# A change to a kernel

A Trainium2 kernel in raw Bass. Each change is traced through the code before it is run; then its result is given, and at the end why.

## The inputs

From the reference program:

~~~python
D_MODEL = 1024
BATCH = 1
SEQ = 1024
DEPTH = 2
DEC_BATCH = 1
DEC_SEQ = 64
PAST_LEN = 512
CHUNK = 64
WIDTH_A = 512
WIDTH_B = 512
MIX_WIDTH = WIDTH_A + WIDTH_B
SSM_GROUP_CH = 16
SSM_GROUPS = WIDTH_A // SSM_GROUP_CH
SSM_STATE = 64
POOL_WINDOWS = (2, 4, 8, 16)
POOL_GROUPS = len(POOL_WINDOWS)
POOL_GROUP_CH = WIDTH_B // POOL_GROUPS
POOL_HIST = max(POOL_WINDOWS) - 1
D_FF = 4 * D_MODEL
RMS_EPS = 1e-5
DT_MIN = 1e-3
DT_MAX = 1e-1
kernel_name = "s5_pool_hybrid_stream_step"
_drawn_inputs = setup_inputs
def setup_inputs(seed: int = 0) -> dict:
    key = jax.random.key(seed)
    ks = jax.random.split(key, 24)
    f32 = jnp.float32
    nrm = lambda k, s, sc: jax.random.normal(k, s, f32) * sc
    n_idx = jnp.arange(SSM_STATE, dtype=f32)
    lam_re = -0.5 + 0.01 * jax.random.normal(ks[5], (DEPTH, SSM_GROUPS, SSM_STATE), f32)
    lam_im = math.pi * n_idx[None, None, :] + 0.01 * jax.random.normal(ks[6], (DEPTH, SSM_GROUPS, SSM_STATE), f32)
    log_dt = jax.random.uniform(ks[7], (DEPTH, SSM_GROUPS), f32, math.log(DT_MIN), math.log(DT_MAX))
    return {
        "x_prompt": nrm(ks[0], (BATCH, SEQ, D_MODEL), 1.0),
        "x_sample": nrm(ks[1], (DEC_BATCH, DEC_SEQ, D_MODEL), 1.0),
        "state_ssm_re": nrm(ks[2], (DEPTH, DEC_BATCH, SSM_GROUPS, SSM_STATE), 0.1),
        "state_ssm_im": nrm(ks[3], (DEPTH, DEC_BATCH, SSM_GROUPS, SSM_STATE), 0.1),
        "state_pool": nrm(ks[4], (DEPTH, DEC_BATCH, POOL_HIST, WIDTH_B), 1.0),
        "g_mix": 1.0 + nrm(ks[8], (DEPTH, D_MODEL), 0.02),
        "g_ffn": 1.0 + nrm(ks[9], (DEPTH, D_MODEL), 0.02),
        "w_in": nrm(ks[10], (DEPTH, D_MODEL, MIX_WIDTH), D_MODEL ** -0.5),
        "ssm_lambda_re": lam_re,
        "ssm_lambda_im": lam_im,
        "ssm_log_dt": log_dt,
        "ssm_b_re": nrm(ks[11], (DEPTH, SSM_GROUPS, SSM_STATE, SSM_GROUP_CH), (2 * SSM_GROUP_CH) ** -0.5),
        "ssm_b_im": nrm(ks[12], (DEPTH, SSM_GROUPS, SSM_STATE, SSM_GROUP_CH), (2 * SSM_GROUP_CH) ** -0.5),
        "ssm_c_re": nrm(ks[13], (DEPTH, SSM_GROUPS, SSM_GROUP_CH, SSM_STATE), (2 * SSM_STATE) ** -0.5),
        "ssm_c_im": nrm(ks[14], (DEPTH, SSM_GROUPS, SSM_GROUP_CH, SSM_STATE), (2 * SSM_STATE) ** -0.5),
        "ssm_d": nrm(ks[15], (DEPTH, WIDTH_A), 1.0),
        "w_glu": nrm(ks[16], (DEPTH, WIDTH_A, WIDTH_A), WIDTH_A ** -0.5),
        "w_pool": nrm(ks[17], (DEPTH, POOL_GROUPS, POOL_GROUP_CH, POOL_GROUP_CH), POOL_GROUP_CH ** -0.5),
        "pool_scale": 1.0 + nrm(ks[18], (DEPTH, WIDTH_B), 0.05),
        "w_out": nrm(ks[19], (DEPTH, MIX_WIDTH, D_MODEL), MIX_WIDTH ** -0.5),
        "w_ff1": nrm(ks[20], (DEPTH, D_MODEL, D_FF), D_MODEL ** -0.5),
        "w_ff2": nrm(ks[21], (DEPTH, D_FF, D_MODEL), D_FF ** -0.5),
        "g_final": 1.0 + nrm(ks[22], (D_MODEL,), 0.02),
    }
def setup_inputs(seed=0):
    import zlib
    import numpy as np
    out = dict(_drawn_inputs(seed))
    spreads = {}
    factors = {'ssm_lambda_re': 3.14, 'ssm_c_re': 3.127, 'ssm_c_im': 3.169, 'g_final': 2.815}
    for name, (base, spread) in spreads.items():
        noise = np.random.default_rng([zlib.crc32(name.encode()), seed]).standard_normal(out[name].shape)
        drawn = base * np.exp(spread * noise) if base else spread * noise
        out[name] = __import__('jax').numpy.asarray(drawn.astype(out[name].dtype))
    for name, factor in factors.items():
        out[name] = (out[name] * factor).astype(out[name].dtype)
    return out
~~~

## The kernel

This version passes the check below. Parts that the changes do not touch are left out, as marked.

~~~python
from contextlib import ExitStack
import numpy as np
import concourse.bass as bass
from concourse import mybir
F32 = mybir.dt.float32
F32R = mybir.dt.float32r
ALU = mybir.AluOpType
ACT = mybir.ActivationFunctionType
P = 128
DM = 1024
LAYERS = 2
SEQ, DSEQ = 1024, 64
BLK = 8
JP, JS = SEQ // BLK, DSEQ // BLK
J = JP + JS
JW = J + 1
T = BLK * J
TB = -(-T // 128)
KD = DM // P
KA = 4
DFF = 4 * DM
GROUPS, CH, ST = 32, 16, 64
GP = GROUPS // 2
# ... lines 24 to 35 left out
C_BRE = C_M + NM * GP
C_BIM, C_CRE, C_CIM = C_BRE + 256, C_BRE + 512, C_BRE + 768
C_ID = C_BRE + 1024
# ... lines 39 to 42 left out
D_D, D_INIT, ND = 0, 32, 64
# ... lines 44 to 89 left out
def hybrid_trunk(nc, x_in, w_blocks, w_pool, prep_in, gain0, layer_in, dstate_in,
# ... lines 91 to 97 left out
    k_dram = nc.dram_tensor("k_dram", (LAYERS, CH, GROUPS, 240), F32, kind="Internal").ap()
    SM = small_numbers()
    with ExitStack() as ctx:
        base = ((nc.sbuf_base + 31) // 32) * 32
        words = (nc.sbuf_usable_end - base) // 4
        def at(name, offset, shape, dt=F32):
            assert offset + int(np.prod(shape[1:])) <= words, name
            return nc.alloc_sbuf_tensor_at(name, list(shape), dt, offset=base + 4 * offset)
        def sem(name):
            return ctx.enter_context(nc.semaphore(name))
# ... lines 108 to 119 left out
        H = KD * T
# ... lines 121 to 126 left out
        G = 3 * H
# ... lines 128 to 131 left out
        ya = at("y_a", G + 4352, [P, KA, T])
        yah = at("y_a_high", G, [P, KA, T], F32R)
        yal = at("y_a_low", G + 4352, [P, KA, T], F32R)
        E = G + 4352 + GP * 2 * JW
        rot = at("rotations", E, [P, 2, 2, GP // 2, J])
        bt_all = at("drive_weights", E + 4352, [P, GP, 2, P])
# ... lines 138 to 143 stand in the diff
            def __init__(self, l):
                o = E + (4352, 0)[l]
                def here(name, shape):
                    nonlocal o
                    o += int(np.prod(shape[1:]))
                    return at(f"{name}_{l}", o - int(np.prod(shape[1:])), shape)
                self.pp = here("prep_in", [P, C_HIST])
                self.pwr = here("power_re", [P, NM, GP])
                self.pwi = here("power_im", [P, NM, GP])
                self.bbr = here("bbar_re", [P, GP, CH])
# ... lines 154 to 167 stand in the diff
                    z = o
                    self.rot = at("rotations_1", o, [P, 2, 2, GP // 2, J])
                    self.rot_tmp = at("rot_products_1", o + 4352, [P, 2, 512])
                    self.bt = here("bt_stage", [P, 4, 2, P])
# ... lines 172 to 178 stand in the diff
                    for i, n in enumerate(("mag", "phase", "turns", "reduced", "sine")))
                self.q = at(f"prep_small_{l}", z + 1360, [P, 12, GP])
        R = E + 8704
# ... lines 182 to 186 left out
        A = R + 6144
# ... lines 188 to 191 left out
        S = A + 3264
# ... lines 193 to 197 left out
        dd = at("d_and_init", S + 184, [P, ND])
        by_token = at("rstd_by_token", G + 4352 + TB * P, [P, TB])
        diag = at("rstd_diagonal", G + 4352, [P, TB * P])
        prep_of = [Prep(l) for l in range(LAYERS)]
        ps = [ctx.enter_context(nc.psum_tensor(f"tile{i}", [P, 3, 512], F32)) for i in range(2)]
        sm = [ctx.enter_context(nc.psum_tensor(f"small{i}", [P, 512], F32)) for i in range(2)]
# ... lines 204 to 208 left out
        small_done = sem("small_done")
        small_free = sem("small_free")
# ... lines 211 to 225 left out
        bc_in = sem("bc_in")
        dd_in = sem("dd_in")
# ... lines 228 to 231 left out
        tables_made = sem("tables_made")
        prep_a = sem("prep_a")
        x_quart = sem("x_quart")
# ... lines 235 to 240 stand in the diff
        bt_in = sem("bt_in")
        cy_out = sem("cy_out")
        k_out = sem("k_out")
# ... lines 244 to 283 left out
        class Steps:
            def __init__(self, eng, semaphore):
                self.eng, self.sem, self.n = eng, semaphore, 0
            def __call__(self, ins):
                ins.then_inc(self.sem, 1)
                self.n += 1
            def wait(self):
                if self.n:
                    self.eng.wait_ge(self.sem, self.n)
# ... lines 293 to 301 left out
        def last_tile(i):
            c, m = divmod(i, KD)
            a, b = CHUNKS[c]
            return c, m, slice(a * J, b * J), ps[i % 6 // 3][:, i % 3, 0:(b - a) * J]
        def folded(slot, half):
            return slot.rearrange("p (n k m) -> p k n m", n=2, k=KA)[:, 2 * half:2 * half + 2]
        def no_gaps(k):
# ... lines 309 to 314 stand in the diff
            def fetch(b):
                l, n = divmod(b, NB)
                if b > 1:
                    sp.wait_ge(wlo_made, b - 1)
                cc, n = divmod(n - B_FF, 8)
                if cc < 0 or n < KA:
                    src = w_blocks[b if cc < 0 else l * NB + B_FF + 16 * (cc // 2) + KA * (cc % 2) + n]
                    sp.dma_start(raw[:, b % 2, :], src).then_inc(raw_landed[b % 2], 16)
# ... lines 323 to 328 left out
            def store_u(l, q):
                if l == 0 and q < 2:
                    sp.wait_ge(ua_made, q + 1)
# ... lines 332 to 352 left out
            for l in range(LAYERS):
                LB, LT = l * NB, l * NT
                for b in range(2, B_FF + 2):
# ... lines 356 to 358 left out
                    if b == 3:
# ... lines 360 to 365 left out
                        sp.dma_start(wp[:, :, :].rearrange("p k d -> p (k d)"), w_pool[l]).then_inc(wp_in, 16)
                        sp.dma_start(ident[:, :], prep_in[l, :, C_ID:C_ID + P]).then_inc(wp_in, 16)
                    if 4 <= b < 8:
                        turn_u(l, b - 4)
                    if b == B_WOB + 2:
                        for m in range(6):
                            if m in (0, 2, 3):
                                sp.wait_ge(dlo_made, KA * l + (2, 0, 3, 4)[m])
                            sp.dma_start(x[:, m, :], (x_in, x_hist)[l][m]).then_inc(x_back[m], 16)
                for b in range(B_FF + 2, NB + 2):
                    if LB + b < LAYERS * NB:
                        fetch(LB + b)
                    if l == 0 and b == B_FF + 2:
                        sp.wait_ge(zlo_made, KA)
                        sp.wait_ge(st_v, 4)
                        load_prep(1)
                    if l == 0 and b == B_FF + 8 * 7 + 3:
# ... lines 383 to 389 stand in the diff
                a, b = CHUNKS[c]
                for m in range(0, KD, n):
                    sp.wait_ge(y_made, KD * c + m + n)
                    sp.dma_start(y_out[m:m + n, :, a * J:b * J].rearrange("m p t -> p m t"),
                                 x[:, m:m + n, a * J:b * J]).then_inc(y_out_s, 16)
        @block.tensor
        def _(pe):
            def products(tile, slot, col, k, xh, xl, first, last):
                for n, (wt, xt) in enumerate(((whi, xh), (whi, xl), (wlo, xh))):
                    lhs = wt[:, slot, col * P:(col + 1) * P]
                    for c, (a, b) in enumerate(CHUNKS):
                        mm = pe.matmul(ps[tile][:, c, 0:(b - a) * J], lhs, xt[:, k, a * J:b * J],
                                       start=(first and n == 0), stop=(last and n == 2))
                return mm
            def product(tile, slot, col0, n_k, xh, xl, ready=None, backwards=False):
                order = list(range(n_k))[::-1] if backwards else list(range(n_k))
                for k in order:
                    if ready:
                        ready(k)
                    mm = products(tile, slot, col0 + k, k, xh, xl, k == order[0], k == order[-1])
# ... lines 410 to 426 left out
            def token_sums():
                out = small_at(SM["token sums"])
                pe.wait_ge(first_added, KD - 1)
                for i in range(TB):
                    n = min(P, T - P * i)
                    mm = pe.matmul(out[0:n, i:i + 1], rms[:, P * i:P * i + n], ones[:, 0:1], start=True, stop=True)
# ... lines 433 to 439 left out
            def turns(l, q):
                d = prep_of[l]
                pe.wait_ge(x_quart, l * 4 + q + 1)
                for ri in range(2):
                    out = small_at(SM["turn", l, q, ri])
                    for g in range(4):
                        mm = pe.transpose(out[:, g * P:(g + 1) * P],
                                          d.xq[:, ri, g, :, :].rearrange("p t c -> p (t c)"),
                                          d.pp[:, C_ID:C_ID + P])
                    mm.then_inc(small_done, 1)
            def kernels(l, q):
# ... lines 451 to 461 stand in the diff
                                mm.then_inc(small_done, 1)
            def drives(l, q):
                pe.wait_ge(ublk_in[q], 16 * BLK * (l + 1))
                if l == 0:
                    pe.wait_ge(small_free, SM["turn", 0, q, 1] + 1 + 2)
                elif q == 0:
                    pe.wait_ge(bt_in, 16)
                for g in range(4):
# ... lines 470 to 472 left out
                    for ri in range(2):
                        for gl in range(2):
                            mm = pe.matmul(out[ST * gl:ST * gl + ST, ri * J:(ri + 1) * J],
# ... lines 476 to 479 left out
            for l in range(LAYERS):
                LB, LT = l * NB, l * NT
                def mixes():
                    pe.wait_ge(wp_in, 32 * (l + 1))
                    out = small_at(SM["mix", l])
                    for k in range(KA):
                        mm = pe.transpose(out[:, k * P:(k + 1) * P], wp[:, k, :], ident[:, :])
                    mm.then_inc(small_done, 1)
                def fold(i):
# ... lines 489 to 492 left out
                    for half in range(2):
                        out = small_at(SM["fold", l, i, half])
                        for k in range(2):
                            mm = pe.matmul(out[:, k * 2 * P:(k + 1) * 2 * P], wp[:, 2 * half + k, :],
                                           folded(raw[:, b % 2, :], half)[:, k], start=True, stop=True)
                        mm.then_inc(small_done, 1)
                def first_tiles():
# ... lines 500 to 502 left out
                    for k in range(KD):
                        pe.wait_ge(h_made, k + 1)
                        mm = products(0, 0, k, k, hhi, hlo, k == 0, k == KD - 1)
                        if k == KD - 1:
                            mm.then_inc(tile_done, 1)
# ... lines 508 to 515 left out
                for t in range(0 if l else 2, KD):
                    tile_at(LT + t)
                    block_at(LB + t)
# ... lines 519 to 525 stand in the diff
                            sum_part(2 * l, 0)
                            sum_part(2 * l, 1)
# ... lines 528 to 550 left out
                def wob(n):
                    half_tile(B_WOB, T_WOB, n, dhi, dlo)
# ... lines 553 to 564 left out
                def carry(q):
# ... lines 566 to 569 left out
                    for u in range(4 * q, 4 * q + 4, 2):
# ... lines 571 to 576 left out
                        for i in range(2):
                            for ri in range(2):
                                for gl in range(2):
                                    rows = slice(ST * gl, ST * gl + ST)
                                    mm = pe.matmul(sm[gl][:, i * J:(i + 1) * J], cy[rows, u + i, ri, :],
                                                   w[rows, u + i, ri, 0:J], start=False, stop=(i == 1 and ri == 1))
                                    if i == 1 and ri == 1:
                                        mm.then_inc(carry_done, 1)
                if l == 0:
# ... lines 586 to 588 left out
                    wob(2)
                    wob(3)
                    carry(0)
                    wob(4)
                    pe.wait_ge(carry_free, 4)
# ... lines 594 to 602 stand in the diff
                    first_wobs_end()
# ... lines 604 to 606 left out
                    wob(2)
# ... lines 608 to 674 left out
            def last_products(i, ks):
                _, m, cols, out = last_tile(i)
                wh, wl = w_parts(ff_block(1, NC - 1, KA + m // 2))
                for k in ks:
                    lhs = slice((KA * (m % 2) + k) * P, (KA * (m % 2) + k + 1) * P)
                    for n, (wt, xt) in enumerate(((wh, ghi), (wh, glo), (wl, ghi))):
                        mm = pe.matmul(out, wt[:, lhs], xt[:, k, cols],
# ... lines 682 to 696 left out
            for i in range(4, 3 * KD):
                if i >= 6:
                    pe.wait_ge(last_free, i - 5)
# ... lines 700 to 706 stand in the diff
        def _(act):
            act.sem_inc(small_free, 2)
            def split_hi(b):
                act.wait_ge(raw_landed[b % 2], 16 * (b // 2 + 1))
                act.activation(w_parts(b)[0], raw[:, b % 2, :], ACT.Copy).then_inc(whi_made, 1)
            def fold_out(l, i):
                b = l * NB + B_WOB + i
                for half in range(2):
                    n = SM["fold", l, i, half]
                    act.wait_ge(small_done, n + 1)
                    act.activation(folded(raw[:, b % 2, :], half),
                                   sm[n % 2][:, :].rearrange("p (k n m) -> p k n m", k=2, n=2),
                                   ACT.Copy).then_inc(small_free, 1)
                act.wait_ge(small_free, n + 1 + 2)
# ... lines 721 to 752 left out
            def spread_out():
                for c, (a, b) in enumerate(CHUNKS):
                    n = SM["spread", c]
                    act.wait_ge(small_done, n + 1)
                    act.activation(rms[:, a * J:b * J], sm[n % 2][:, 0:(b - a) * J], ACT.Copy).then_inc(small_free, 1)
            def turns(l, q):
                d = prep_of[l]
                if l == 0 and q:
                    act.wait_ge(small_done, SM["drive", 0, 4 * q - 1] + 1)
# ... lines 762 to 766 left out
                for ri in range(2):
                    n = SM["turn", l, q, ri]
                    act.wait_ge(small_done, n + 1)
                    act.activation(d.bt[:, :, ri, :], sm[n % 2][:, :].rearrange("p (g n) -> p g n", n=P),
                                   ACT.Copy).then_inc(small_free, 1)
# ... lines 772 to 785 stand in the diff
                    act.wait_ge(small_done, n + 1)
                    act.activation(w[:, g, :, 0:J], sm[n % 2][:, 0:2 * J].rearrange("p (r j) -> p r j", j=J),
                                   ACT.Copy).then_inc(small_free, 1)
            def mixes(l):
                act.wait_ge(lp_in, 16 * (l + 1))
                n = SM["mix", l]
# ... lines 792 to 796 left out
                act.sem_inc(small_free, 1)
                act.sem_inc(mix_made, 1)
            def decays(l, q):
                if l * 4 + q:
                    act.wait_ge(scan_v, l * 4 + q)
                act.wait_ge(tables_made, l + 1)
# ... lines 803 to 814 left out
            def sines(l):
                d = prep_of[l]
                act.wait_ge(angles_made, l + 1)
                act.activation(d.mag[:, :, :], d.mag[:, :, :], ACT.Exp).then_inc(prep_a, 1)
                act.activation(d.s[:, :, :], d.r[:, :, :], ACT.Sin).then_inc(prep_a, 1)
                act.activation(d.k[:, :, :], d.r[:, :, :], ACT.Sin, scale=0.5).then_inc(prep_a, 1)
# ... lines 821 to 823 left out
            def first_high(m):
                act.wait_ge(x_in_s[m], 16)
                act.activation(hhi[:, m, :], x[:, m, :], ACT.Copy, scale=g0[:, m:m + 1]).then_inc(hhi_made, 1)
# ... lines 827 to 835 left out
            for m in range(2, KD):
                first_high(m)
                first_square(m - 1)
# ... lines 839 to 844 stand in the diff
                act.wait_ge(first_added, KD - 1)
                for pt_, out in halves(ps[t], (tr, ts)[t][:, :]):
                    ins = act.activation(out, pt_, ACT.Copy)
                ins.then_inc(tile_free, 1)
            for l in range(LAYERS):
                LB, LT = l * NB, l * NT
                def pooled_high(i):
                    act.wait_ge(tile_done, LT + KD)
                    act.wait_ge(diff_made, l * KA + i + 1)
                    for at_cols, frames in no_gaps(KA - 1 - i):
                        ins = act.activation(at_cols(dhi), frames, ACT.Copy)
                    ins.then_inc(dhi_made, 1)
                for t in range(KD):
                    if l == 0 and t < 2:
                        raw_tile(t)
# ... lines 860 to 866 stand in the diff
                        spread_out()
# ... lines 868 to 994 left out
            def last_roots(c):
# ... lines 996 to 998 left out
                act.activation(rms[:, a * J:b * J], sm[n % 2][:, 0:(b - a) * J], ACT.Sqrt,
                               scale=1.0 / DM, bias=eps_col[:, :]).then_inc(small_free, 1)
            for j in range(2):
                ahead(ff_block(1, NC - 1, KA + 2 + j), ff1_tile(1, NC - 1, KA - 1))
            for i in range(3 * KD):
                c, m, cols, _ = last_tile(i)
                act.wait_ge(last_free, i + 1)
# ... lines 1006 to 1012 stand in the diff
            act.wait_ge(hist_out_s, 16 * LAYERS)
            act.wait_ge(fin_out, 16 * LAYERS)
        @block.vector
        def _(v):
            step = Steps(v, dve)
# ... lines 1018 to 1023 stand in the diff
            def split_lo(b):
                if b < LAYERS * NB:
                    v.wait_ge(whi_made, b + 1)
                    hi, lo = w_parts(b)
                    v.tensor_tensor(lo, raw[:, b % 2, :], f32(hi), ALU.subtract).then_inc(wlo_made, 1)
            def low_h(m, n, gain):
                v.wait_ge(hhi_made, n + 1)
                v.scalar_tensor_tensor(hlo[:, m, :], x[:, m, :], gain[:, m:m + 1], f32(hhi[:, m, :]),
                                       ALU.mult, ALU.subtract).then_inc(h_made, 1)
            def add_first(m):
# ... lines 1034 to 1036 left out
                v.tensor_tensor(rms[:, :], rms[:, :], (tr, ts)[m % 2][:, :], ALU.add).then_inc(first_added, 1)
# ... lines 1038 to 1044 left out
            def angles(l):
                d = prep_of[l]
                lre, lim = d.pp[:, C_LRE:C_LRE + GP], d.pp[:, C_LIM:C_LIM + GP]
                ms = d.pp[:, C_M:C_M + NM * GP].rearrange("p (m g) -> p m g", g=GP)
                v.wait_ge(prep_a, l * 4 + 1)
                tt(d.q[:, 1, :], lre, d.q[:, 0, :], ALU.mult)
                tt(d.q[:, 2, :], lim, d.q[:, 0, :], ALU.mult)
                step.wait()
                tt(d.mag[:, :, :], ms, over(d.q[:, 1, :], NM), ALU.mult)
                tt(d.th[:, :, :], ms, over(d.q[:, 2, :], NM), ALU.mult)
                step.wait()
                step(v.tensor_scalar(d.k[:, :, :], d.th[:, :, :], 1.0 / TWO_PI, MAGIC, ALU.mult, ALU.add))
                step.wait()
                step(v.tensor_scalar(d.k[:, :, :], d.k[:, :, :], MAGIC, None, ALU.subtract))
                step.wait()
                step(v.scalar_tensor_tensor(d.r[:, :, :], d.k[:, :, :], -C1, d.th[:, :, :], ALU.mult, ALU.add))
                step.wait()
                step(v.scalar_tensor_tensor(d.r[:, :, :], d.k[:, :, :], -C2, d.r[:, :, :], ALU.mult, ALU.add))
                step.wait()
                step(v.scalar_tensor_tensor(d.r[:, :, :], d.k[:, :, :], -C3, d.r[:, :, :], ALU.mult, ALU.add))
                step.wait()
                v.tensor_scalar(d.r[:, :, :], d.r[:, :, :], 3.1415925, -3.1415925, ALU.min,
                                ALU.max).then_inc(angles_made, 1)
# ... lines 1068 to 1070 left out
            def discretised(l):
# ... lines 1072 to 1095 left out
                ttw(d.q[:, 6, :], d.q[:, 6, :], d.q[:, 7, :], ALU.add)
                tt(d.q[:, 8, :], d.q[:, 8, :], d.q[:, 9, :], ALU.subtract)
# ... lines 1098 to 1103 stand in the diff
                qi = d.q[:, 8, :].unsqueeze(2).broadcast_to([P, GP, CH])
                br = d.pp[:, C_BRE:C_BRE + 256].rearrange("p (g c) -> p g c", c=CH)
                bi = d.pp[:, C_BIM:C_BIM + 256].rearrange("p (g c) -> p g c", c=CH)
                t0, t1 = (a[:, :, :].rearrange("p m g -> p (m g)")[:, 0:256].rearrange("p (g c) -> p g c", c=CH)
                          for a in (d.th, d.k))
                tt(d.bbr[:, :, :], qr, br, ALU.mult)
                tt(t0, qi, bi, ALU.mult)
                tt(d.bbi[:, :, :], qr, bi, ALU.mult)
                tt(t1, qi, br, ALU.mult)
                step.wait()
                tt(d.bbr[:, :, :], d.bbr[:, :, :], t0, ALU.subtract)
                tt(d.bbi[:, :, :], d.bbi[:, :, :], t1, ALU.add)
                v.tensor_scalar(d.nci[:, :, :], d.pp[:, C_CIM:C_CIM + 256].rearrange("p (g c) -> p g c", c=CH),
# ... lines 1117 to 1150 stand in the diff
                        if i:
                            ins.then_inc(rot_made, 1)
                        else:
                            step(ins)
            def drive_weights(l, q):
                d = prep_of[l]
                if q:
                    v.wait_ge(small_done, SM["turn", l, q - 1, 1] + 1)
# ... lines 1159 to 1163 left out
                t0, t1 = (d.pt[:, i, 0:512].rearrange("p (g m c) -> p g m c", m=BLK, c=CH) for i in range(2))
# ... lines 1165 to 1175 left out
            def carry_weights(l, q):
# ... lines 1177 to 1184 left out
                t0, t1 = (d.pt[:, i, :].rearrange("p (g m c) -> p g m c", m=BLK + 1, c=CH) for i in range(2))
# ... lines 1186 to 1191 left out
                tt(d.yq[:, 0, :, :, :], t0, t1, ALU.subtract)
                step.wait()
                tt(t0, pr, ab[1][0], ALU.mult)
                tt(t1, pi, ab[1][1], ALU.mult)
# ... lines 1196 to 1215 stand in the diff
                step(v.memset(s1[:, :, 0:1], 0.0))
                step.wait()
# ... lines 1218 to 1253 left out
            def scan(l, q):
# ... lines 1255 to 1265 left out
                rows = w[:, g, :, :].rearrange("p g r j -> p (g r j)")
                v.tensor_tensor_scan(rows, decay[:, :, :, :].rearrange("p g r j -> p (g r j)"),
                                     rows, 0.0, ALU.mult, ALU.add).then_inc(scan_v, 1)
            def post(l, q, tmp=late):
# ... lines 1270 to 1277 left out
                v.tensor_copy(w[:, g, :, JP],
                              dd[:, D_INIT:D_INIT + 2 * GP].rearrange("p (r g) -> p g r", r=2)[:, g, :]).then_inc(st_v, 1)
# ... lines 1280 to 1286 left out
            for m in range(KD):
                v.wait_ge(x_in_s[m], 16)
                low_h(m, m, g0)
                if m < 2:
# ... lines 1291 to 1299 stand in the diff
                def win_a(t):
                    v.wait_ge(tile_done, LT + t + 1)
# ... lines 1302 to 1347 left out
                def wob(m):
                    v.wait_ge(x_back[m], 16 * (l + 1))
                    if m == 0:
                        v.wait_ge(lp_in, 16 * (l + 1))
                    add_to_x(LT + T_WOB + m, m)
                    if m == 5:
                        split_lo(LB + B_WOB + 4)
                if l == 0:
                    split_lo(3)
                    drive_weights(0, 0)
                    v.wait_ge(small_free, SM["spread", 2] + 1 + 2)
                    first_u(0)
                    first_u(1)
                    carry_weights(0, 0)
# ... lines 1362 to 1374 stand in the diff
                    rotations(0, 2)
                    pre(0, 0)
# ... lines 1377 to 1390 stand in the diff
                    pooled_low(1)
                    pooled_low(2)
# ... lines 1393 to 1399 stand in the diff
                    post(0, 0)
                    pre(0, 1, late)
                    wob(2)
                    scan(0, 1)
                    split_lo(10)
# ... lines 1405 to 1475 left out
                for cc in range(NC):
# ... lines 1477 to 1503 left out
                    for m in range(KD):
                        n = ff2_tile(l, cc, m)
                        add_to_x(n, m)
                        if m % 2:
                            split_lo(ff_block(l, cc, KA + m // 2) + 2)
                        if l == 0 and cc == 1 and m == 2:
# ... lines 1510 to 1517 stand in the diff
                a, b = CHUNKS[c]
                v.wait_ge(small_free, SM["sum", 4, c] + 1 + 2)
                v.reciprocal(rms[:, a * J:b * J], rms[:, a * J:b * J]).then_inc(rstd, 1)
                v.wait_ge(rstd, 12 + c + 1)
            def outputs(c, first, last):
                a, b = CHUNKS[c]
                for m in range(first, last):
                    v.scalar_tensor_tensor(x[:, m, a * J:b * J], x[:, m, a * J:b * J], lp[:, L_NEXT + m:L_NEXT + m + 1],
                                           rms[:, a * J:b * J], ALU.mult, ALU.mult).then_inc(y_made, 1)
            for j in range(2):
                split_lo(ff_block(1, NC - 1, KA + 2 + j))
            for i in range(3 * KD):
# ... lines 1530 to 1542 stand in the diff
        def _(pool):
            def add_squares(phase):
                for m in range(1, KD):
                    pool.wait_ge(sq_made, 8 * phase + m + 1)
# ... lines 1547 to 1552 stand in the diff
                               ).then_inc(rot_out, 16)
            def drive_weights_out(q):
                pool.wait_ge(small_free, SM["turn", 1, q, 1] + 1 + 2)
                pool.dma_start(bt_dram[:, 4 * q:4 * q + 4, :, :], prep_of[1].bt[:, :, :, :]).then_inc(bt_out, 16)
            def carry_weights_out(l, q):
                pool.wait_ge(y_quart, l * 4 + q + 1)
                for ri in range(2):
                    pool.dma_start(cy_dram[l, :, 4 * q:4 * q + 4, ri, :],
# ... lines 1561 to 1570 stand in the diff
                g = slice(8 * q, 8 * q + 8)
                for tau in range(BLK):
                    a = CH * (BLK - 1 - tau)
                    pool.dma_start(kin[CH * tau:CH * tau + CH, g, :],
                                   k_dram[l, :, g, a:a + P]).then_inc(kin_in[q], 16)
# ... lines 1576 to 1579 left out
            def x_last_back(l):
                pool.wait_ge(hist_out_s, 16 * (l + 1))
                pool.wait_ge(fin_out, 16 * (l + 1))
                pool.wait_ge(small_free, SM["fold", l, 3, 1] + 1 + 2)
# ... lines 1584 to 1589 left out
            pool.wait_ge(h_made, KA)
# ... lines 1591 to 1608 stand in the diff
            states_out(0)
# ... lines 1610 to 1614 left out
            for q in range(4):
                drive_weights_out(q)
                carry_weights_out(1, q)
# ... lines 1618 to 1624 stand in the diff
            states_out(1)
# ... lines 1626 to 1629 left out
            for c, (a, b) in enumerate(CHUNKS):
                cols = slice(a * J, b * J)
                for m in range(1, KD):
# ... lines 1633 to 1635 left out
                    pool.tensor_tensor(rms[:, cols], rms[:, cols], (tr, ts)[m % 2][:, cols], ALU.add).then_inc(sq_added, 1)
# ... lines 1637 to 1644 left out
def kernel(**inputs):
# ... lines 1646 to 1673 left out
    for l in range(LAYERS):
# ... lines 1675 to 1687 left out
        dstate[l, :, D_D:D_D + GROUPS] = np.tile(d, (BLK, 1))
# ... lines 1689 to 1695 left out
    outs = {"y_t": (KD, P, T), "pool_t": (LAYERS, P, 128), "ssm_t": (LAYERS, P, 64)}
# ... lines 1697 to 1707 left out
~~~

## The check

Each version is built for the chip and then run in the instruction-level simulator with its race detector on. The run must end, and the outputs must be finite and agree with the reference within bounds. A version can fail by a data race, a semaphore race, a deadlock, NaN or inf, wrong values, a read of memory that it has not written, or a refusal by the build. The simulator fills memory that was never written with NaN and refuses most reads of bytes that still belong to an earlier tile.

## Change 1, to the kernel above

~~~diff
--- before.py
+++ after.py
@@ -138,6 +138,7 @@
         zhi = at("z_high", E, [P, KA, T], F32R)
         zlo = at("z_low", E + 4352, [P, KA, T], F32R)
         ph = at("pool_params", E + 8448, [P, 128])
+        first_tmp = at("first_rot_products", G + 4352 + 1280, [P, 2, 512])
         zero = at("zeros", E + 8576, [CH, 112])
         begin = at("decayed_init", E + 8576, [P, 2, GP])
         class Prep:
@@ -154,14 +155,14 @@
                 self.bbi = here("bbar_im", [P, GP, CH])
                 self.nci = here("minus_c_im", [P, GP, CH])
                 self.phase = here("phasor", [P, 2, GP])
-                self.diag = here("d_diagonal", [CH, 8, CH][:1] + [8 * CH])
+                self.diag = here("d_diagonal", [P, 8 * CH])
                 if l == 0:
                     z = E
                     self.rot_tmp = at("rot_products_0", 4480, [P, 2, 512])
                     self.yq = at("y_quarter_0", o, [P, 2, 4, BLK + 1, CH])
                     self.xq, self.bt = xq0, stage0
                     self.pt = at("prep_products_0", 4480, [P, 2, 576])
-                    self.kst = at("k_stage_0", A + 2176, [CH, 2, 4, P])
+                    self.kst = at("k_stage_0", A + 2176, [P, 2, P])
                     self.rot = rot
                     assert o + 1152 <= E + 8448
                 else:
@@ -172,7 +173,7 @@
                     self.xq = here("x_quarter", [P, 2, 4, BLK, CH])
                     self.yq = here("y_quarter", [P, 2, 4, BLK + 1, CH])
                     self.pt = here("prep_products", [P, 2, 576])
-                    self.kst = here("k_stage", [CH, 2, 4, P])
+                    self.kst = here("k_stage", [P, 2, P])
                     assert max(o, z + 4352 + 1024) <= E + 8448
                 self.mag, self.th, self.k, self.r, self.s = (
                     at(f"prep_{n}_{l}", z + 272 * i, [P, NM, GP])
@@ -235,6 +236,8 @@
         y_quart = sem("y_quart")
         k_fixed = sem("k_fixed")
         rot_made = sem("rot_made")
+        first_rot = sem("first_rot")
+        pool_step = sem("gpsimd_step")
         rot_out = sem("rot_out")
         rot_in = sem("rot_in")
         bt_out = sem("bt_out")
@@ -309,6 +312,25 @@
             for f, g in ((slice(0, JP), slice(2, JP + 2)), (slice(JP, J), slice(JP + 4, J + 4))):
                 yield (lambda flat: flat[:, k, :].rearrange("p (t j) -> p t j", j=J)[:, :, f]), ub[:, KA - 1 - k, :, g]
         PREP_CHUNKS = {cc: cc - 3 for cc in range(3, 7)}
+        def doubled(step, tt, l, n, h, tmp):
+            nh = 2 if h == slice(0, 2) else 1
+            r = prep_of[l].rot if nh == 2 else prep_of[l].rot[:, h:h + 1]
+            t0, t1 = (tmp[:, i, 0:nh * 8 * n].rearrange("p (h g j) -> p h g j", h=nh, j=n) for i in range(2))
+            fr, fi = (r[:, :, i, :, n - 1:n].broadcast_to([P, nh, 8, n]) for i in range(2))
+            sr, si = (r[:, :, i, :, 0:n] for i in range(2))
+            for ri, (a, b, op) in enumerate(((sr, si, ALU.subtract), (si, sr, ALU.add))):
+                step.wait()
+                tt(t0, a, fr, ALU.mult)
+                tt(t1, b, fi, ALU.mult)
+                step.wait()
+                tt(r[:, :, ri, :, n:2 * n], t0, t1, op)
+        def first_rotations(step, copy, tt, l, sizes, tmp):
+            d = prep_of[l]
+            step.wait()
+            for i in range(2):
+                copy(d.rot[:, :, i, :, 0:1], d.phase[:, i, :].rearrange("p (h g) -> p h g", h=2).unsqueeze(3))
+            for n in sizes:
+                doubled(step, tt, l, n, slice(0, 2), tmp)
         block = ctx.enter_context(nc.Block())
         @block.sync
         def _(sp):
@@ -383,7 +405,7 @@
                         sp.wait_ge(rot_out, 16)
                         sp.wait_ge(bt_out, 64)
                         sp.wait_ge(cy_out, 256)
-                        sp.wait_ge(k_out, 256)
+                        sp.wait_ge(k_out, 512)
                         sp.dma_start(rot[:, :, :, :, :].rearrange("p h i g j -> p (h i g j)"), rot_dram).then_inc(rot_in, 16)
                         sp.dma_start(bt_all[:, :, :, :], bt_dram).then_inc(bt_in, 16)
             for c, n in enumerate((4, 4, 2)):
@@ -451,11 +473,11 @@
                 d = prep_of[l]
                 pe.wait_ge(y_quart, l * 4 + q + 1)
                 outs = [small_at(SM["kernel", l, q, gl]) for gl in range(2)]
-                for g in range(4):
-                    for ri, b in enumerate((d.bbr, d.bbi)):
+                for ri, b in enumerate((d.bbr, d.bbi)):
+                    for g in range(4):
                         for gl in range(2):
                             rows = slice(ST * gl, ST * gl + ST)
-                            mm = pe.matmul(outs[gl][0:CH, g * P:(g + 1) * P], b[rows, 4 * q + g, :],
+                            mm = pe.matmul(outs[gl][32 * g:32 * g + CH, 0:P], b[rows, 4 * q + g, :],
                                            d.yq[rows, ri, g, 0:BLK, :].rearrange("p t c -> p (t c)"),
                                            start=(ri == 0), stop=(ri == 1))
                             if g == 3 and ri == 1:
@@ -519,7 +541,7 @@
                     def ready(k):
                         if t == 0:
                             pe.wait_ge(h_made, l * 16 + k + 1)
-                        if l == 0 and t == 2 and k == 5:
+                        if l == 0 and t == 2 and k == KA:
                             for c in range(3):
                                 spread(c)
                         if t == 1 and k == 1:
@@ -594,9 +616,9 @@
                     fold(3)
                     wob(5)
                     carry(1)
-                    wob(6)
                     carry(2)
                     carry(3)
+                    wob(6)
                     wob(7)
                 else:
                     first_wobs()
@@ -700,7 +722,7 @@
                 if i < KD and i % 2 == 0:
                     block_at(ff_block(1, NC - 1, KA + i // 2))
                 last_products(i, range(KA)).then_inc(last_done, 1)
-                if i >= KD and i % KD == 4:
+                if i >= KD and i % KD == 2:
                     last_sum(i // KD - 1)
             last_sum(2)
         @block.scalar
@@ -772,14 +794,13 @@
             def kernels(l, q):
                 d = prep_of[l]
                 if l * 4 + q:
-                    act.wait_ge(k_out, 32 * (l * 4 + q))
+                    act.wait_ge(k_out, 64 * (l * 4 + q))
                 if l == 0 and q == 0:
                     act.wait_ge(ua_out, 16 * KA)
                 for gl in range(2):
                     n = SM["kernel", l, q, gl]
                     act.wait_ge(small_done, n + 1)
-                    act.activation(d.kst[:, gl, :, :], sm[n % 2][0:CH, :].rearrange("p (g n) -> p g n", n=P),
-                                   ACT.Copy).then_inc(small_free, 1)
+                    act.activation(d.kst[:, gl, :], sm[n % 2][:, 0:P], ACT.Copy).then_inc(small_free, 1)
             def drives(l, q):
                 for g in range(4 * q, 4 * q + 4):
                     n = SM["drive", l, g]
@@ -839,6 +860,7 @@
                 if m == 2:
                     exponents(0)
             first_square(KD - 1)
+            sines(0)
             act.wait_ge(ones_set, 2)
             def raw_tile(t):
                 act.wait_ge(tile_done, t + 1)
@@ -860,7 +882,6 @@
                     if t < KD - 2:
                         ahead(LB + t + 2, LT + t)
                     if l == 0 and t == 0:
-                        sines(0)
                         token_roots()
                     if l == 0 and t == 1:
                         diagonal()
@@ -1006,7 +1027,7 @@
                 if m > 2:
                     act.wait_ge(sq_added, 21 + 7 * c + m - 2)
                 act.activation(((tr, ts)[m % 2] if m else rms)[:, cols], x[:, m, cols], ACT.Square).then_inc(sq_made, 1)
-                if c and m == 5:
+                if c and m == 2:
                     last_roots(c - 1)
             last_roots(2)
             act.wait_ge(y_out_s, 16 * KD)
@@ -1018,6 +1039,8 @@
             v.sem_inc(tile_free, 2)
             def tt(out, a, b, op):
                 step(v.tensor_tensor(out, a, b, op))
+            def copy(out, a):
+                step(v.tensor_copy(out, a))
             def ttw(out, a, b, op):
                 step.wait()
                 tt(out, a, b, op)
@@ -1098,6 +1121,7 @@
                 ttw(d.q[:, 6, :], d.q[:, 6, :], d.q[:, 4, :], ALU.mult)
                 tt(d.q[:, 8, :], d.q[:, 8, :], d.q[:, 4, :], ALU.mult)
                 if l == 0:
+                    split_lo(2)
                     token_inverse()
                 step.wait()
                 qr = d.q[:, 6, :].unsqueeze(2).broadcast_to([P, GP, CH])
@@ -1117,34 +1141,19 @@
                                 -1.0, None, ALU.mult).then_inc(tables_made, 1)
                 step.wait()
                 v.wait_ge(tables_made, l + 1)
-            def doubled(l, n, h, tmp=None):
-                d = prep_of[l]
-                nh = 2 if h == slice(0, 2) else 1
-                r = d.rot if nh == 2 else d.rot[:, h:h + 1]
-                t0, t1 = ((d.rot_tmp if tmp is None else tmp)[:, i, 0:nh * 8 * n].rearrange("p (h g j) -> p h g j", h=nh, j=n) for i in range(2))
-                fr, fi = (r[:, :, i, :, n - 1:n].broadcast_to([P, nh, 8, n]) for i in range(2))
-                sr, si = (r[:, :, i, :, 0:n] for i in range(2))
-                for ri, (a, b, op) in enumerate(((sr, si, ALU.subtract), (si, sr, ALU.add))):
-                    step.wait()
-                    tt(t0, a, fr, ALU.mult)
-                    tt(t1, b, fi, ALU.mult)
-                    step.wait()
-                    tt(r[:, :, ri, :, n:2 * n], t0, t1, op)
             def rotations(l, piece, tmp=None):
                 d = prep_of[l]
+                tmp = d.rot_tmp if tmp is None else tmp
                 if piece == 0:
-                    step.wait()
-                    for i in range(2):
-                        step(v.tensor_copy(d.rot[:, :, i, :, 0:1],
-                                           d.phase[:, i, :].rearrange("p (h g) -> p h g", h=2).unsqueeze(3)))
-                    for n in (1, 2, 4, 8):
-                        doubled(l, n, slice(0, 2))
+                    first_rotations(step, copy, tt, l, (1, 2, 4, 8), tmp)
                 elif piece == 1:
+                    if l == 0:
+                        v.wait_ge(first_rot, 1)
                     for n in (16, 32):
-                        doubled(l, n, slice(0, 2))
+                        doubled(step, tt, l, n, slice(0, 2), tmp)
                 else:
                     h = piece - 2
-                    doubled(l, 64, h, tmp)
+                    doubled(step, tt, l, 64, h, tmp)
                     step.wait()
                     for i in range(2):
                         ins = v.tensor_copy(d.rot[:, h, i, :, JP:J], d.rot[:, h, i, :, 0:JS])
@@ -1196,20 +1205,6 @@
                 step.wait()
                 v.tensor_tensor(d.yq[:, 1, :, :, :], t0, t1, ALU.subtract).then_inc(y_quart, 1)
                 v.wait_ge(y_quart, l * 4 + q + 1)
-            def fix_kernel(l, q):
-                d = prep_of[l]
-                diag = d.diag[:, :].rearrange("p (g c) -> p g c", c=CH)
-                eye = d.pp[0:CH, C_ID:C_ID + CH].unsqueeze(1).broadcast_to([CH, 8, CH])
-                of = dd[0:CH, D_D + 8 * q:D_D + 8 * q + 8].unsqueeze(2).broadcast_to([CH, 8, CH])
-                if q == 0:
-                    v.wait_ge(dd_in, 16 * (l + 1))
-                step.wait()
-                tt(diag, eye, of, ALU.mult)
-                step.wait()
-                v.wait_ge(small_free, SM["kernel", l, q, 1] + 1 + 2)
-                lag0 = d.kst[:, :, :, 0:CH].rearrange("p a g c -> p g a c")
-                v.tensor_tensor(lag0, lag0, diag.rearrange("p (g a) c -> p g a c", a=2),
-                                ALU.add).then_inc(k_fixed, 1)
             def pooled(l, k):
                 step.wait()
                 step(v.memset(s0[:, :, 0:1], 0.0))
@@ -1291,9 +1286,9 @@
                     split_lo(m)
                 else:
                     add_first(m - 1)
+                if m == KD - 2:
+                    angles(0)
             add_first(KD - 1)
-            angles(0)
-            split_lo(2)
             discretised(0)
             for l in range(LAYERS):
                 LB, LT = l * NB, l * NT
@@ -1362,13 +1357,11 @@
                     drive_weights(0, 1)
                     win_a(2)
                     split_lo(4)
-                    rotations(0, 0)
                     win_a(3)
                     drive_weights(0, 2)
                     split_lo(5)
                     carry_weights(0, 1)
                     rotations(0, 1)
-                    fix_kernel(0, 0)
                     win_b(4)
                     split_lo(6)
                     drive_weights(0, 3)
@@ -1377,14 +1370,12 @@
                     win_b(5)
                     carry_weights(0, 2)
                     split_lo(7)
-                    fix_kernel(0, 1)
                     pooled(0, 3)
                     win_b(6)
                     rotations(0, 3)
                     carry_weights(0, 3)
                     split_lo(8)
                     pooled(0, 2)
-                    fix_kernel(0, 2)
                     pooled(0, 1)
                     win_b(7)
                     pooled_low(0)
@@ -1393,7 +1384,6 @@
                     pooled(0, 0)
                     pooled_low(3)
                     split_lo(9)
-                    fix_kernel(0, 3)
                     scan(0, 0)
                     wob(0)
                     wob(1)
@@ -1510,8 +1500,6 @@
                             rotations(1, 0)
                         if l == 0 and cc == 2 and m == 2:
                             rotations(1, 3)
-                        if l == 0 and m == 6 and cc in PREP_CHUNKS:
-                            fix_kernel(1, PREP_CHUNKS[cc])
                         if cc == NC - 1 and l + 1 < LAYERS:
                             low_h(m, l * 16 + 16 + m, lp[:, L_NEXT:L_NEXT + KD])
             def last_inverse(c):
@@ -1530,13 +1518,11 @@
                 c, m, cols, out = last_tile(i)
                 v.wait_ge(last_done, i + 1)
                 v.tensor_tensor(x[:, m, cols], out, x[:, m, cols], ALU.add).then_inc(last_free, 1)
-                if c == 2 and m < 4:
-                    outputs(0, 4 + m, 5 + m)
-                if c and m == 5:
+                if c and m == 3:
                     last_inverse(c - 1)
-                if c and m > 5:
-                    outputs(c - 1, 2 * (m - 6), 2 * (m - 5))
-            outputs(1, 4, KD)
+                if c and m > 3:
+                    ends = (0, 2, 4, 6 if c == 1 else 5, 8)
+                    outputs(c - 1, ends[m - 4], ends[m - 3])
             last_inverse(2)
             outputs(2, 0, KD)
         @block.gpsimd
@@ -1547,6 +1533,32 @@
                     if m > 1:
                         pool.wait_ge(sq_added, 7 * (phase - 1) + m - 1)
                     pool.tensor_tensor(rms[:, :], rms[:, :], (tr, ts)[m % 2][:, :], ALU.add).then_inc(sq_added, 1)
+            step = Steps(pool, pool_step)
+            def tt(out, a, b, op):
+                step(pool.tensor_tensor(out, a, b, op))
+            def ttw(out, a, b, op):
+                step.wait()
+                tt(out, a, b, op)
+            def copy(out, a):
+                step(pool.tensor_copy(out, a))
+            def fix_kernel(l, q):
+                d = prep_of[l]
+                diag = d.diag[:, :].rearrange("p (g a c) -> p g a c", a=2, c=CH)
+                eye = (d.pp[:, C_ID:C_ID + P].rearrange("p (g c) -> p g c", g=4)[:, :, 0:CH]
+                       .unsqueeze(2).broadcast_to([P, 4, 2, CH]))
+                of = (dd[:, D_D + 8 * q:D_D + 8 * q + 8].rearrange("p (g a) -> p g a", a=2)
+                      .unsqueeze(3).broadcast_to([P, 4, 2, CH]))
+                if q == 0:
+                    pool.wait_ge(bc_in, 16 * (l + 1))
+                    pool.wait_ge(dd_in, 16 * (l + 1))
+                step.wait()
+                tt(diag, eye, of, ALU.mult)
+                ttw(diag[:, 0:2], diag[:, 0:2], diag[:, 2:4], ALU.add)
+                ttw(diag[:, 0], diag[:, 0], diag[:, 1], ALU.add)
+                step.wait()
+                pool.wait_ge(small_free, SM["kernel", l, q, 1] + 1 + 2)
+                lag0 = d.kst[:, :, 0:CH]
+                pool.tensor_tensor(lag0, lag0, diag[:, 0], ALU.add).then_inc(k_fixed, 1)
             def rotations_out():
                 pool.wait_ge(rot_made, 4)
                 pool.dma_start(rot_dram, prep_of[1].rot[:, :, :, :, :].rearrange("p h i g j -> p (h i g j)")
@@ -1561,10 +1573,11 @@
                                    prep_of[l].yq[:, ri, :, 1:BLK + 1, :].rearrange("p g m c -> p g (m c)")
                                    ).then_inc(cy_out, 16)
             def kernels_out(l, q):
+                fix_kernel(l, q)
                 pool.wait_ge(k_fixed, l * 4 + q + 1)
-                for gl in range(2):
-                    pool.dma_start(k_dram[l, :, 8 * q + gl:8 * q + 8:2, 112:240],
-                                   prep_of[l].kst[:, gl, :, :]).then_inc(k_out, 16)
+                for g in range(4):
+                    pool.dma_start(k_dram[l, :, 8 * q + 2 * g:8 * q + 2 * g + 2, 112:240],
+                                   prep_of[l].kst[32 * g:32 * g + CH, :, :]).then_inc(k_out, 16)
             def carry_in(l, q):
                 g = slice(4 * q, 4 * q + 4)
                 pool.dma_start(cy[:, g, :, :], cy_dram[l, :, g, :, :]).then_inc(cy_in[q], 16)
@@ -1591,18 +1604,22 @@
             for l in range(LAYERS):
                 pool.dma_start(k_dram[l, :, :, 0:112], zero[:, :].unsqueeze(1).broadcast_to([CH, GROUPS, 112])
                                ).then_inc(k_zero, 16)
+            pool.wait_ge(tables_made, 1)
+            first_rotations(step, copy, tt, 0, (1, 2, 4, 8), first_tmp)
+            step.wait()
+            pool.sem_inc(first_rot, 1)
             for q in range(4):
                 carry_weights_out(0, q)
                 if q < 3:
                     kernels_out(0, q)
             pool.wait_ge(cy_out, 128)
-            pool.wait_ge(k_out, 96)
+            pool.wait_ge(k_out, 192)
             pool.wait_ge(k_zero, 32)
             pool.wait_ge(tile_done, KD)
             for q in range(3):
                 carry_in(0, q)
             kernels_out(0, 3)
-            pool.wait_ge(k_out, 128)
+            pool.wait_ge(k_out, 256)
             carry_in(0, 3)
             y_in(0, 0)
             y_in(0, 1)
@@ -1618,7 +1635,7 @@
                 kernels_out(1, q)
             add_squares(2)
             pool.wait_ge(cy_out, 256)
-            pool.wait_ge(k_out, 256)
+            pool.wait_ge(k_out, 512)
             pool.wait_ge(tile_done, NT + KD)
             for q in range(4):
                 carry_in(1, q)
~~~

### Trace

1. Hunks in order.
 - `first_tmp`: 1024 words at G+5632..G+6656.
 - `diag` and `kst` change from 16 partitions to 128; `kst` shrinks from 1024 to 256 words.
 - New semaphores `first_rot`, `pool_step`; `doubled` and `first_rotations` become shared helpers.
 - SP: `k_out` 256→512.
 - PE: kernel outputs go to partitions 32g..32g+15, columns 0:128, with ri outermost; spreads at k=4; `wob(6)` after `carry(3)`; `last_sum` at i%8==2.
 - ACT: `k_out` 64 per quarter; one 128-partition copy; `sines(0)` earlier; `last_roots` at m==2.
 - DVE: `split_lo(2)` inside `discretised`; `angles(0)` at m==6; `rotations(0,0)` and all `fix_kernel` calls removed; output order changed.
 - GpSimd: first rotations, `fix_kernel`, four stores per quarter, waits doubled.

2. Kernel matmuls. For g=0..3 and gl=0,1 the output is `outs[gl][32*g:32*g+CH, 0:P]`. The two gl values go to different banks, and each g has its own 32-partition quadrant. The Trainium skill's PSUM page says a first matmul clears the written bits of the whole bank on the quadrants it touches. ri=0 for g=1 touches quadrant 1 only, so g=0's bits stand, and ri=1 adds in all four. The new ri-outer order is sound. Start partitions 0/32/64/96 are legal column tiles.

3. Does the copy `sm[n % 2][:, 0:P]` read unwritten PSUM? Partitions 32g+16..32g+31 are not written by these matmuls. Before them, the quarter's `turns` transposed into full 128-partition, 512-column outputs, one per ri, and the three spreads were read over all partitions too. These alternate over both banks, so the bytes are old but written and finite. Only `kst[32 * g:32 * g + CH, :, :]` is stored, which leaves the old rows behind.

4. Diagonal arithmetic. `eye[p,g,a,c]` is 1 where p = 32g+c. `of` is d for group 8q+2g+a on row p; `np.tile(d, (BLK, 1))` repeats the 16 channels over 128 rows, so row 32g+c carries channel c. Folding 4→2→1 leaves d at row 32g+c, column c, for each a. `kst[:, a, 0:CH]` takes it, and the store sends a=0,1 to groups 8q+2g+a, the old mapping (8q+gl stepping 2). The product and both folds are separated by `step.wait()`, which GpSimd needs between dependent instructions. All operands are SBUF, with three free dims at most.

5. Counts. One quarter makes 4×16=64: ACT waits 0, 64, 128, ... 448; GpSimd waits 192 after three quarters, 256 after four, 512 after eight; SP 512. All printed sites agree. `k_fixed` is incremented and waited by GpSimd at l*4+q+1, so the next quarter's diagonal write follows the previous add. ACT's next `kst` write waits on the stores.

6. Could layer 1's load overwrite `dd` or `pp` while GpSimd still reads them? `fix_kernel(0,3)` precedes its stores, then `pool.wait_ge(k_out, 256)`, then the `kin` loads that the convolution needs, and `load_prep(1)` waits for `zlo_made`, which follows the y of every quarter. The chain replaces DVE order. `bc_in` and `dd_in` are both waited at q==0; the load lines are left out.

7. `first_rotations` on GpSimd. It writes `rot` at E, over `mag`, `th`, `k`, `r`, `s`, `q` (E..E+1552). Their last DVE readers stand before the `tables_made` increment, and GpSimd waits for it. `phase` lies outside. Sizes 1, 2, 4, 8 fill columns 0..15; the largest temporary use is 2·8·8=128 words per half. Each RAW and WAR has a `step.wait()`. `first_rot` is raised only after the last wait, and DVE's `rotations(0, 1)` waits for it before n=16.

8. `first_tmp` against its neighbours. TB=9, so the diagonal spans G+4352..G+5504 and `by_token` ends at G+5513; 5632 clears both. E = G+4352+16·2·137, which suggests `w` occupies G+4352..G+8736; its line is left out. If so, g=4 starts at G+5448 and ends at G+5722, overlapping the temporary. ACT writes `w[:, 4]` in `drives(0,1)`, which needs turn 1, the u blocks and the ring. Does a wait connect that to `first_rot`? DVE waits for it after `drive_weights(0,2)` and `carry_weights(0,1)`. ACT's `kernels(0,1)` waits for `k_out` 64, which follows the rotations on GpSimd. Whether that call, or another chain, stands before `drives(0,1)` is in left-out lines. In time the 26 small operations start at `tables_made`, ahead of tile 3. This stays open as the chief risk.

9. Startup order. DVE reaches `angles(0)` at m=6 after `add_first(5)`; its `prep_a` comes from ACT at m==2. ACT's `sines(0)` then waits for `angles_made`, and nothing on DVE before that needs ACT past `first_square`. `split_lo(2)` needs `whi_made` 3, from ACT's `ahead` at t=0, which is before `token_roots`; `token_inverse` follows. No cycle. The spreads at k=4 need ACT's diagonal at t=1, which needs tiles 0 and 1 only.

10. `wob(6)` after `carry(3)`. DVE must not wait for `wob(6)`'s tile before its scans and posts 2 and 3. DVE's order after `split_lo(10)` is left out, so this cannot be settled.

11. Tail. PE runs `last_sum(0)` at i=10, `last_sum(1)` at i=18. It needs squares through i=7 or 15, which need DVE adds already issued. ACT's roots follow its i=10 square; DVE's i=11 add precedes `last_inverse(0)`. PE's i=11 products need only `last_free` 6. No cycle. Outputs for c=1 are 0–2, 2–4, 4–6, 6–8; for c=2 the third ends at 5. `y_made` reaches 8, 16, 24 in the order SP stores.

12. Weighing. No printed line shows a certain fault. The riskiest new access is `first_tmp` under what is probably `w`; no printed line closes it fully, though the drives come later. `wob(6)` is the next doubt. The new kernel layout closes through the four-quadrant stores and doubled counts. A pass is the likelier forecast, with a data race as the main alternative.

Verdict before the run: it passes the check (chance of passing: 62 in 100).

### Result

The version failed with a data race.

~~~text
RaceCondition: Single-core race (core 0)
WRITE(states_70) without proper synchronization with prior op READ(first_rot_products_79) which is Pool instruction #15, but this WRITE is only synchronized with Pool instructions through #4.
Prior Instruction I-17680 :  PL TensorTensor wait:S[gpsimd_step]>=7 out=[dt.float32@rotations_74_set+1089:[[4352, 128], [2176, 2], [136, 8]]] in=[dt.float32@first_rot_products_79_set:[[1024, 128], [1, 16]], dt.float32@first_rot_products_79_set+512:[[1024, 128], [1, 16]]] op=AluOpType.add  update:S[gpsimd_step]++1
Current Instruction I-13886 : ACT Activation wait:S[small_done]>=15 out=[dt.float32@states_70_set+1096:[[4384, 128], [137, 2], [1, 136]]] in=[dt.float32@small0_set:[[512, 128], [1, 272]], 0, 1, 0] func=ActivationFunctionType.Copy  update:S[small_free]++1
~~~

## Trying a fix

Step 8 found it: `states_70_set+1096` is `w[:, 4]`, written by ACT's `drives(0, 1)`; `first_rot_products_79_set` is `first_tmp`, read by Pool #15. ACT is ordered only behind Pool #4. The scratch needs bytes reused only after `first_rot`; the later columns of `rot` qualify.

~~~diff
--- before.py
+++ after.py
@@ -139,5 +139,4 @@
         zlo = at("z_low", E + 4352, [P, KA, T], F32R)
         ph = at("pool_params", E + 8448, [P, 128])
-        first_tmp = at("first_rot_products", G + 4352 + 1280, [P, 2, 512])
         zero = at("zeros", E + 8576, [CH, 112])
         begin = at("decayed_init", E + 8576, [P, 2, GP])
@@ -316,5 +315,8 @@
             nh = 2 if h == slice(0, 2) else 1
             r = prep_of[l].rot if nh == 2 else prep_of[l].rot[:, h:h + 1]
-            t0, t1 = (tmp[:, i, 0:nh * 8 * n].rearrange("p (h g j) -> p h g j", h=nh, j=n) for i in range(2))
+            if tmp is None:
+                t0, t1 = (r[:, 1, :, :, 16 * i + 16:16 * i + 16 + n] for i in range(2))
+            else:
+                t0, t1 = (tmp[:, i, 0:nh * 8 * n].rearrange("p (h g j) -> p h g j", h=nh, j=n) for i in range(2))
             fr, fi = (r[:, :, i, :, n - 1:n].broadcast_to([P, nh, 8, n]) for i in range(2))
             sr, si = (r[:, :, i, :, 0:n] for i in range(2))
@@ -1606,5 +1608,5 @@
                                ).then_inc(k_zero, 16)
             pool.wait_ge(tables_made, 1)
-            first_rotations(step, copy, tt, 0, (1, 2, 4, 8), first_tmp)
+            first_rotations(step, copy, tt, 0, (1, 2, 4, 8), None)
             step.wait()
             pool.sem_inc(first_rot, 1)
~~~

The products now use columns 16..23 and 32..39 of `rot[:, 1]`, clear of columns 0..15 and of the small preparation arrays. DVE first writes those columns in `rotations(0, 1)`, behind `first_rot`, so the race closes. No semaphore count or space total changes. What may still show is a second fault in left-out orders: `wob(6)` behind `carry(3)`, or the 128-partition `kst`. A pass is the likelier outcome. Chance of passing: 76 in 100.

The patched version passed the check.

The run confirms that the race is gone; it was not run on a chip. The patch cures the fault: the products no longer lie under the states, and DVE first overwrites their new columns behind `first_rot`. It adds no wait and keeps the first rotations on GpSimd, giving up only the separate temporary. The new columns also clear states 5 to 7: size 1 already reached state 6 through the second half of the temporary, and only size 8 reached states 5 and 7. No hunk was tested alone.

## Why change 1 failed

The deciding rule is the message's: a write on one engine needs a semaphore chain after an earlier read of the same bytes on another engine. Before the change, DVE's first rotations used `rot_products_0` at 4480, away from the states, so no such chain was needed. The Trainium skill's overview calls unsynced concurrent access a real hazard, so a chip could get wrong rotations or states; whether timing would expose it is not run.

The trace in hindsight. Step 8 reached the exact pair, with the right span of the g=4 states (G+5448 to G+5722), and quoted DVE's late wait, but left the question open. Step 12 then discounted it with "though the drives come later", a guess about time in place of an order.

The printed lines leaned the other way: `drive_weights(0, 1)` precedes `rotations(0, 1)`, the new wait exists only on DVE, and `drives` shows only `small_done`. The one rescue named, `kernels(0,1)`, would order ACT only if the call stood before `drives(0, 1)`. Its wait for `k_out` 64 needs only quarter 0's stores, but its copies need `carry_weights(0, 1)`, which DVE issues after `drive_weights(0, 2)`. ACT's order is in left-out lines, so the call proved nothing; the message shows that no such wait stood before the write.

Step 8 also named only g=4, while the sizes used reach states 4 to 7. Its count of 26 operations is right. Step 10's doubt over `wob(6)` is unchanged in the patched version, so it caused no failure in that run.

To carry over. When work moves to another engine with a temporary laid over a buffer used later, find the chain of waits that orders that buffer's first writer after the temporary's last use; a wait on the engine that consumes the result holds another engine only if that engine in turn waits for something issued after it.
